# A change to a kernel

A Trainium2 kernel in Tile. Each change is traced through the code before it is run; then its result is given, and at the end why.

## The inputs

From the reference program:

~~~python
D_MODEL = 1024
BATCH = 1
SEQ = 1024
DEPTH = 2
GRID_W = 64
CTX_LEN = 256
N_EVEN = (DEPTH + 1) // 2
N_ODD = DEPTH // 2
D_FF = -(-8 * D_MODEL // (3 * 256)) * 256
RMS_EPS = 1e-6
FOURIER_CH = D_MODEL // 2
FOURIER_GROUPS = 4
FOURIER_GDIM = FOURIER_CH // FOURIER_GROUPS
HY_CH = D_MODEL - FOURIER_CH
HY_ORDER = 2
HY_SHORT = 3
HY_BANDS = 16
HY_EMB = 1 + 2 * HY_BANDS
HY_FILTER_HID = 64
HY_FAST_DECAY = 0.3
HY_SLOW_DECAY = 1.5
HY_DECAY_TARGET = 1e-2
AB_IN = FOURIER_CH + (HY_ORDER + 1) * HY_CH
NA_HEADS = 16
NA_HEAD_DIM = D_MODEL // NA_HEADS
NA_KH_MAX = 8
NA_KW = 16
NA_QCOLS = NA_KW
NA_KCOLS = 2 * NA_KW
kernel_name = "hybrid_fnet_hyena_natten_dit"
_drawn_inputs = setup_inputs
def setup_inputs(seed: int = 0) -> dict:
    key = jax.random.key(seed)
    ks = jax.random.split(key, 26)
    D = D_MODEL
    def nrm(k, shape, s):
        return jax.random.normal(k, shape, jnp.float32) * s
    return {
        "x": nrm(ks[0], (BATCH, SEQ, D), 1.0),
        "c": nrm(ks[1], (BATCH, D), 1.0),
        "ctx": nrm(ks[2], (BATCH, CTX_LEN, D), 1.0),
        "c_ctx": nrm(ks[3], (D,), 1.0),
        "ada_w": nrm(ks[4], (DEPTH, D, 6 * D), 0.5 * D ** -0.5),
        "ada_b": nrm(ks[5], (DEPTH, 6 * D), 0.02),
        "norm1_g": 1.0 + nrm(ks[6], (DEPTH, D), 0.02),
        "norm2_g": 1.0 + nrm(ks[7], (DEPTH, D), 0.02),
        "ffn_w_gate": nrm(ks[8], (DEPTH, D, D_FF), D ** -0.5),
        "ffn_w_up": nrm(ks[9], (DEPTH, D, D_FF), D ** -0.5),
        "ffn_w_down": nrm(ks[10], (DEPTH, D_FF, D), D_FF ** -0.5),
        "ab_w_in": nrm(ks[11], (N_EVEN, D, AB_IN), D ** -0.5),
        "ab_w_out": nrm(ks[12], (N_EVEN, FOURIER_CH + HY_CH, D), D ** -0.5),
        "hy_conv_w": nrm(ks[13], (N_EVEN, HY_SHORT, (HY_ORDER + 1) * HY_CH), HY_SHORT ** -0.5),
        "hy_conv_b": nrm(ks[14], (N_EVEN, (HY_ORDER + 1) * HY_CH), 0.02),
        "hy_f_w1": nrm(ks[15], (N_EVEN, HY_EMB, HY_FILTER_HID), HY_EMB ** -0.5),
        "hy_f_b1": nrm(ks[16], (N_EVEN, HY_FILTER_HID), 0.02),
        "hy_f_freq": 1.0 + nrm(ks[17], (N_EVEN, HY_FILTER_HID), 0.02),
        "hy_f_w2": nrm(ks[18], (N_EVEN, HY_FILTER_HID, HY_FILTER_HID), HY_FILTER_HID ** -0.5),
        "hy_f_b2": nrm(ks[19], (N_EVEN, HY_FILTER_HID), 0.02),
        "hy_f_w3": nrm(ks[20], (N_EVEN, HY_FILTER_HID, 2 * HY_ORDER * HY_CH), HY_FILTER_HID ** -0.5),
        "hy_bias": nrm(ks[21], (N_EVEN, HY_ORDER, HY_CH), 0.5),
        "na_w_qkv": nrm(ks[22], (N_ODD, D, 3 * D), D ** -0.5),
        "na_w_out": nrm(ks[23], (N_ODD, D, D), D ** -0.5),
        "na_rpb": nrm(ks[24], (N_ODD, NA_HEADS, 2 * NA_KH_MAX - 1, 2 * NA_KW - 1), 0.1),
        "final_g": 1.0 + nrm(ks[25], (D,), 0.02),
    }
def setup_inputs(seed=0):
    import zlib
    import numpy as np
    out = dict(_drawn_inputs(seed))
    spreads = {}
    factors = {'norm1_g': 8.0,
     'norm2_g': 6.653,
     'hy_conv_b': 8.0,
     'hy_f_w1': 3.333,
     'hy_f_b1': 8.0,
     'hy_f_freq': 8.0,
     'hy_f_w2': 2.947,
     'hy_f_b2': 8.0,
     'hy_f_w3': 3.165,
     'na_rpb': 8.0,
     'final_g': 2.813}
    for name, (base, spread) in spreads.items():
        noise = np.random.default_rng([zlib.crc32(name.encode()), seed]).standard_normal(out[name].shape)
        drawn = base * np.exp(spread * noise) if base else spread * noise
        out[name] = __import__('jax').numpy.asarray(drawn.astype(out[name].dtype))
    for name, factor in factors.items():
        out[name] = (out[name] * factor).astype(out[name].dtype)
    return out
~~~

## The kernel

This version passes the check below. Parts that the changes do not touch are left out, as marked.

~~~python
import math
from contextlib import ExitStack, nullcontext
import numpy as np
import concourse.bass as bass
import concourse.tile as tile
from concourse import mybir
from concourse.masks import make_identity
F32 = mybir.dt.float32
F32R = mybir.dt.float32r
F16 = mybir.dt.float16
BF16 = mybir.dt.bfloat16
AF = mybir.ActivationFunctionType
# ... lines 13 to 15 left out
P = 128
D = 1024
KB = D // P
# ... lines 19 to 50 left out
def hyena_consts(L):
    f = np.float32
    H = L // 2
    nb = H // P
# ... lines 55 to 75 left out
    kes = ke.copy()
# ... lines 77 to 99 left out
    nb = H // P
# ... lines 101 to 116 left out
    _, c, s, _ = fourier_consts(LAT)
# ... lines 118 to 122 left out
    _, c, s, _ = fourier_consts(CTX)
# ... lines 124 to 162 left out
class Builder:
# ... lines 164 to 192 left out
    def G(self, dt=F32, w=512):
        return self.pg.tile([P, w], dt, tag="g", name=self.nm("g"))
# ... lines 195 to 203 left out
        return self.PQ() if self.pk >= 6 else self.pp.tile([P, 512], F32, tag="ps", name=self.nm("ps"))
    def PP(self):
        return self.pp.tile([P, 512], F32, tag="ps", name=self.nm("ps"))
# ... lines 207 to 216 left out
    def ldr(self, out, in_):
        self.last_ldr = self.nc.gpsimd.dma_start(out, in_).ins
    def tap(self, name, ap):
        if self.taps is not None and name in self.taps:
# ... lines 221 to 223 left out
    def mm(self, o, l, r, st, sp):
        self.nc.tensor.matmul(o, l, r, start=st, stop=sp)
    def split(self, src, hi, lo, pool=False):
        nc = self.nc
        self.last_hi = nc.scalar.copy(hi, src).ins
# ... lines 229 to 236 left out
    def pair3(self):
        self.p3 = (getattr(self, "p3", 0) + 1) % 3
        tags = ("ws", "ws") if self.p3 == 0 else ("wh", "wl")
        return [self.shifted(g, n) for g, n in zip(tags, ("wh", "wl"))]
    def weights(self, src, w=1024, cut=False, keep=None, wide=False, load=None):
        st = self.S4() if wide else self.pw.tile([P, 1024], F32, tag="ws", name=self.nm("ws"))
# ... lines 243 to 249 left out
    def mat(self, w, dt=F32R):
        self.mk ^= 1
        return self.pw.tile([P, w], dt, tag=("wh", "wl")[self.mk], name=self.nm("mat"))
    def cmat(self, w, src, view=None, small=False, shift=False):
        if small:
            st, m = self.S2(F16), self.S2(F32R, w)
            self.ld(view(st[:, :w]) if view else st[:, :w], src)
            self.nc.scalar.copy(m, st[:, :w])
            return m
        st = self.pw.tile([P, w], F16, tag="ws", name=self.nm("cs"))
        self.ld(view(st) if view else st, src)
        if shift:
            self.mk ^= 1
            m = self.shifted(("wh", "wl")[self.mk], "mat", w)
        else:
            m = self.mat(w)
        self.nc.scalar.copy(m, st)
        return m
    def lin(self, wh, wl, off, ks, x, pcs, view=lambda x: x):
        acc = {pc: self.PS() for pc in pcs}
        n = len(ks)
        for i, kb in enumerate(ks):
            sl = slice(off + i * P, off + (i + 1) * P)
            for w, part in ((wh, 0), (wh, 1), (wl, 0)):
                for pc in pcs:
                    self.mm(acc[pc][:, :WID[pc]], w[:, sl], view(x.ap(part, kb, pc)),
                            i == 0 and w is wh and part == 0, i == n - 1 and w is wl)
        return acc
    def new_act(self, pcs=PCS, wide=True, blocks=range(KB)):
        act = Act()
        for pc in (0, 1):
            for b in blocks if pc in pcs else ():
                if wide:
                    t = self.S4(F32R)
                    act.put(0, b, pc, t[:, :512])
                    act.put(1, b, pc, t[:, 512:])
                else:
                    act.put(0, b, pc, self.S2(F32R))
                    act.put(1, b, pc, self.S2(F32R))
        if 2 in pcs:
            bl = list(blocks)
            for i in range(0, len(bl), 2):
                for part in (0, 1):
                    t = self.S2(F32R)
                    for j in range(2):
                        act.put(part, bl[i + j], 2, t[:, j * 256:(j + 1) * 256])
        return act
    def new_half(self, act, keys):
        w = WID[keys[0][1]]
        t = self.S4(F16, 2048) if w == 512 else self.S2(F16, 1024)
        for k in range(4):
            b, pc = keys[k // 2]
            act.put(k % 2, b, pc, t[:, k * w:(k + 1) * w])
    def weights16(self, src, scale, w=1024, cut=False, load=None):
        st = self.pw.tile([P, 1024], F32, tag="ws", name=self.nm("ws"))
        hi, lo = (self.pw.tile([P, 1024], F16, tag=g, name=self.nm(g)) for g in ("wh", "wl"))
        (load or self.ld)(st.rearrange("p (n k) -> p n k", n=4) if cut else st[:, :w], src)
        self.half_split(st[:, :w], scale, hi[:, :w], lo[:, :w])
        return hi, lo
    def setup(self):
        nc, a = self.nc, self.a
        self.ident = self.C(P)
        make_identity(nc, self.ident)
        self.ones = self.C(P)
        nc.vector.memset(self.ones, 1.0)
        self.wcol = self.C(132)
        self.sums_of = self.C(72)
        self.eps = self.C(1)
        nc.vector.memset(self.eps, EPS)
        self.mask = self.C(4)
        self.ld(self.mask, a["mask"])
        self.gs = self.C(40)
        self.ld(self.gs, a["gs"])
    def ada_begin(self):
        nc, a = self.nc, self.a
        self.ada = {(l, c): self.C(48) for l in (0, 1) for c in (0, 1)}
        self.adab = self.C(96)
        self.ld(self.adab, a["ada_b"])
    def ada_first(self):
        nc, a = self.nc, self.a
        cond = self.C(16)
# ... lines 331 to 348 stand in the diff
            sl = slice(m * 8, m * 8 + 8)
            for c in (0, 1):
                t = self.ada[(0, c)]
                nc.vector.tensor_tensor(t[:, sl], col[:, 0:16].rearrange("p (n c) -> p c n", c=2)[:, c],
                                        self.adab[:, sl], ADD)
                if m == 1:
                    nc.vector.scalar_tensor_tensor(t[:, sl], t[:, sl], 1.0, self.gs[:, 0:8], op0=ADD, op1=MUL)
    def load_cond(self, conds=(0, 1), wide=True):
        self.cond, self.condw = [], []
        for nme in [("c", "c_ctx")[i] for i in conds]:
            t = self.S4() if wide else None
            self.condw.append(t)
            t = [t[:, :512], t[:, 512:]] if wide else [self.S2(), self.S2()]
            for j, x in enumerate(t):
                self.ld(x, self.a[nme][:, j * 512:(j + 1) * 512].partition_broadcast(P))
                self.nc.scalar.activation(x, x, AF.Silu)
            self.cond.append(t)
    def ada_group(self, l, m, conds, where):
        nc, a = self.nc, self.a
        for nb in range(m * 8, m * 8 + 8):
            if where == "s2":
                st = [self.S2(), self.S2()]
                for j in (0, 1):
                    self.ld(st[j], a["ada_w"][l, nb, :, j * 512:(j + 1) * 512])
            else:
                t = self.mat(1024, F32) if where == "mat" else self.S4()
                (self.ldr if where == "s4" else self.ld)(t, a["ada_w"][l, nb])
                st = [t[:, :512], t[:, 512:]]
            for c in reversed(conds):
                col = self.ada[(l, c)][:, nb:nb + 1]
                if where != "s2":
                    o = t if c == 0 else self.T(BF16, 1024)
                    nc.vector.tensor_tensor_reduce(o, t, self.condw[c], 1.0, 0.0, MUL, ADD, col)
                    continue
                half = self.pt.tile([P, 2], F32, tag="ah", name=self.nm("ah"))
                for j in (0, 1):
                    o = st[j] if c == 0 else self.T()
                    nc.vector.tensor_tensor_reduce(o, st[j], self.cond[c][j], 1.0, 0.0, MUL, ADD,
                                                   half[:, j:j + 1])
                nc.vector.tensor_tensor(col, half[:, 0:1], half[:, 1:2], ADD)
            yield
        sl = slice(m * 8, m * 8 + 8)
        for c in conds:
            t = self.ada[(l, c)]
            nc.vector.tensor_tensor(t[:, sl], t[:, sl], self.adab[:, l * 48 + m * 8:l * 48 + m * 8 + 8], ADD)
            if m in (1, 4):
                g = (0 if m == 1 else 2) + l
                nc.vector.scalar_tensor_tensor(t[:, sl], t[:, sl], 1.0, self.gs[:, g * 8:g * 8 + 8], op0=ADD, op1=MUL)
    def ada_col(self, l, pc, m, b):
        return self.ada[(l, 1 if pc == 2 else 0)][:, m * 8 + b:m * 8 + b + 1]
    def square(self, x, b, pc):
        nc = self.nc
        w = WID[pc]
        t = self.TK()
        nc.scalar.activation(t[:, :w], x, AF.Square)
        if pc not in self.sq:
            self.sq[pc] = [t[:, :w]]
        else:
            acc = self.sq[pc][0]
            nc.vector.tensor_tensor(acc, acc, t[:, :w], ADD)
    def rms_begin(self, pc, accs=None, c0=0):
        nc = self.nc
        n = WID[pc] // P
        accs = accs or self.sq.pop(pc)
        ps = self.PS() if self.banks == 8 else self.PQ()
        for j in range(n):
            sl = slice(c0 + j * P, c0 + (j + 1) * P)
            for i, acc in enumerate(accs):
                self.mm(ps[:, 2 * j:2 * j + 1], acc[:, sl], self.ones[:, 0:1], i == 0, i == len(accs) - 1)
        c = self.pt.tile([P, 16], F32, tag="st", name=self.nm("st"))
        nc.scalar.activation(c[:, :n], ps[:, :2 * n].rearrange("p (n k) -> p n k", k=2)[:, :, 0], AF.Sqrt,
                             scale=1.0 / D, bias=self.eps)
        nc.vector.reciprocal(c[:, :n], c[:, :n])
        return c
    def rms_end(self, pc, c, copy=True):
        nc = self.nc
        w = WID[pc]
        t = self.T()
        for j in range(w // P):
            nc.scalar.mul(t[:, j * P:(j + 1) * P], self.ident, c[:, j:j + 1])
        ps = self.PS() if self.banks == 8 else self.PQ()
        self.mm(ps[:, :w], self.ones, t[:, :w], True, True)
        if copy:
            nc.scalar.copy(t[:, :w], ps[:, :w])
# ... lines 433 to 456 left out
    def norm(self, h, pcs, l, m, act):
        for pc, r in zip(pcs, self.rms(pcs)):
            for b in range(KB):
                self.norm_block({b: h.ap(0, b, pc)}, b, pc, l, m, act, r)
    def filter_mlp(self):
# ... lines 462 to 489 left out
        for sq, c0, cw in (("l", 0, 512), ("c", 512, 128)):
            ta, tb = self.S2(F32R, cw), self.S2(F32R, cw)
            cs = slice(c0, c0 + cw)
            nc.scalar.copy(ta[0:64], x[0:64, cs])
            nc.vector.tensor_tensor(ta[64:128], x[0:64, cs], ta[0:64].bitcast(F32), SUB)
            nc.scalar.copy(tb[64:128], x[64:128, cs])
# ... lines 496 to 498 left out
        self.ldr(self.sgn, a["sgn"][:, :512])
        self.alt = self.C(4, F32R)
        self.ldr(self.alt, a["sgn"][:, 512:516])
# ... lines 502 to 506 left out
        nb = 4 if sq == "l" else 1
# ... lines 508 to 542 left out
        nb = 4 if sq == "l" else 1
# ... lines 544 to 562 left out
        ps = self.PS()
# ... lines 564 to 572 left out
    def filter_spectrum(self, sq, o, raw):
        nc, a = self.nc, self.a
        nb = 4 if sq == "l" else 1
# ... lines 576 to 582 left out
        nc.scalar.copy(fh[0][0:1, :], re[0:1, :])
# ... lines 584 to 586 left out
        alt, one = self.alt[:, 2:4], self.alt[0:1, 0:2]
# ... lines 588 to 607 left out
        for i in (0, 1, 2, 3):
# ... lines 609 to 631 left out
            for fb in range(nb):
# ... lines 633 to 636 left out
                nc.scalar.copy(t, accs[fb])
# ... lines 638 to 642 left out
        for _ in tot:
# ... lines 644 to 661 left out
    def in_proj(self, u, fill):
# ... lines 663 to 671 left out
        sums, cols = self.sums_of, self.wcol
# ... lines 673 to 693 left out
        for k, nb in enumerate(order):
            stage(k + 3)
            halves(k + 1)
            acc = self.lin(*ready.pop(k), 0, range(KB), u, PCS)
# ... lines 698 to 732 left out
    def hy_forward(self, sq, o):
        nc, a = self.nc, self.a
        PS, T = (self.PS, self.T) if sq == "l" else (self.PQ, self.T)
        nb = 4 if sq == "l" else 1
# ... lines 737 to 739 left out
        for b in range(nb):
            for s in (0, 1):
                ps = PS()
                for cb in range(4):
                    nc.tensor.transpose(ps[:, cb * P:(cb + 1) * P], ab[cb][:, s * H + b * P:s * H + (b + 1) * P],
                                        self.ident)
# ... lines 746 to 750 left out
        for cls in (0, 1):
            for fb in range(nb):
                spec = []
                for i, s in ((cls, cls), (2 + cls, 1 - cls)):
# ... lines 755 to 757 left out
                    for b in range(nb):
                        sl = slice(b * P, (b + 1) * P)
# ... lines 760 to 788 left out
    def hy_inverse(self, sq, o, y):
        nc, a = self.nc, self.a
        PS, T = (self.PS, self.T) if sq == "l" else (self.PQ, self.T)
        nb = 4 if sq == "l" else 1
# ... lines 793 to 797 left out
        for h in range(H // hw):
# ... lines 799 to 805 left out
            def product(part, fi, i, fb, cb):
                kind, cls = (0, i) if i < 2 else (1, i - 2)
                cs = slice(cb * P, (cb + 1) * P)
                for f in range(fb, min(fb + 2, nb)):
                    m = ms[(i, fb)][:, (f % 2) * 512:(f % 2) * 512 + 512]
                    if nb == 4:
                        yh, yl = (q[:, (f % 2) * 512:(f % 2) * 512 + 512][:, cs] for q in Y[(kind, cls, f // 2)])
                        first, last = fi == 0 and f == 0, fi == 1 and f == nb - 1
                        sl = slice(part * 256, part * 256 + 256)
                    else:
                        yh, yl = (q[:, cs] for q in Y[(kind, cls, 0)])
                        first, last = fi == 0 and part == 0, fi == 1 and part == 1
                        sl = slice(0, 256)
# ... lines 819 to 887 left out
    def channels(self, prs, cg, nb, PS):
        outs = []
        for src, off, nbk in ((prs[0], 0, nb), (prs[1], 128, nb), (prs[2], 0, 1)):
            dh, dl = self.S2(F32R, nbk * P), self.S2(F32R, nbk * P)
            for b0 in range(0, nbk, 2):
                bs = range(b0, min(b0 + 2, nbk))
                ps = PS()
                for b in bs:
                    o = ps[:, (b - b0) * 256:(b - b0) * 256 + 256]
                    sl = slice(b * P, (b + 1) * P)
# ... lines 898 to 906 left out
    def fourier_load(self, sq):
        cg = self.S2(F32R)
        self.ldr(cg[:, :256], self.a["cg_" + sq][0])
        self.ldr(cg[:, 256:], self.a["cg_" + sq][1])
# ... lines 911 to 916 left out
        ps = PS()
# ... lines 918 to 932 left out
    def fourier_send(self, prs, cg, g):
        c = 0
        for parts in self.channels(prs, cg, 4, self.PS):
            for t in parts:
                w = t.shape[1]
                self.ldr(self.fd[g][:, c:c + w], t.bitcast(F32))
                c += w
        yield
    def fourier_out(self, oe, oo, raw, H, T):
# ... lines 942 to 944 left out
        nc.scalar.copy(so[:, :H], oo)
# ... lines 946 to 953 left out
    def fourier_l(self, y):
# ... lines 955 to 963 left out
        for i in (0, 1):
            for b in range(4):
                m = self.S4(F32R)
                self.ldr(m[:, :512], a["fc_l"][i, b, 0])
                self.ldr(m[:, 512:], a["fc_l"][i, b, 1])
# ... lines 969 to 971 left out
        for g in range(4):
            ae, ao, am = ops.pop(g)
            ye, yo = self.PS(), self.PS()
            for b in range(4):
                sl = slice(b * P, (b + 1) * P)
                m = mats[(0, b)]
                if b == 0:
                    for j, (xh, xl) in ((0, (ae[0][:, sl], ae[1][:, sl])), (1, am)):
                        c0 = slice(j * 256, j * 256 + 256)
                        c1 = slice(512 + j * 256, 512 + j * 256 + 256)
# ... lines 982 to 1001 left out
    def fourier_c(self, y):
# ... lines 1003 to 1005 left out
        for i in range(3):
            m = self.S2(F32R)
            self.ldr(m[:, :256], a["fc_c"][i, 0])
            self.ldr(m[:, 256:], a["fc_c"][i, 1])
# ... lines 1010 to 1031 left out
    def out_proj(self, wname, y, groups, h, l, m, after, fill):
        nc, a = self.nc, self.a
        todo = [nb for pcs in groups for nb in range(KB)]
# ... lines 1035 to 1039 left out
        for pcs in groups:
            for nb in range(KB):
                wh, wl = ready.pop(0)
                fetch()
                acc = self.lin(wh, wl, 0, range(KB), y, pcs)
# ... lines 1045 to 1064 left out
    def operand_scale(self, l, m, conds):
# ... lines 1066 to 1070 left out
        for c in conds:
            for k in (0, 1):
                j = 2 * c + k
                sl = slice((m + k) * 8, (m + k) * 8 + 8)
# ... lines 1075 to 1092 left out
    def qkv_sums(self):
# ... lines 1094 to 1096 left out
        src += [a[n][b] for n in ("wq", "wk", "w_out2") for b in range(KB)]
        for l, i in ((0, 0), (1, 0), (1, 1)):
            src += [a[n][l, 2 * i + k] for n in ("gate", "up") for k in (0, 1)]
        for j, k in enumerate((32, 33, 34, 35, *range(32), *range(36, 44))):
            t = self.S4()
            self.ldr(t, src[k])
# ... lines 1103 to 1133 left out
        ps = self.PS()
# ... lines 1135 to 1140 left out
    def scale_cols(self, sums, cols, k, n=1):
        nc = self.nc
        ps = self.over_partitions(sums.rearrange("p (i k) -> p i k", i=n))
# ... lines 1144 to 1161 left out
    def wino_second(self, h, l, m, r):
# ... lines 1163 to 1166 left out
        def out(key, j, src):
            hi, lo = self.pair((key, j))
            nc.scalar.copy(hi, src)
# ... lines 1170 to 1212 left out
    def wino_weights(self, key, done=None, half=None):
# ... lines 1214 to 1224 left out
        else:
            st = [self.pw.tile([P, 1024], F32, tag="ws", name=self.nm("ws")), self.S4()]
# ... lines 1227 to 1251 left out
    def wino_steps(self, w, tile, ctile=None):
        nc = self.nc
        def prod(ps, a, b, first):
            for j in range(4):
                (wh, wl), (xh, xl) = w[a], self.X[(b, j)]
                sl = slice(j * P, (j + 1) * P)
                for x, y in ((wh, xh), (wh, xl), (wl, xh)):
                    nc.tensor.matmul(ps, x[:, sl], y, start=first and j == 0 and x is wh and y is xh,
                                     stop=j == 3 and x is wl, skip_group_check=True)
        def snap(ps, tile=tile):
            t = tile()
            nc.scalar.copy(t, ps)
# ... lines 1264 to 1295 left out
    def ffn(self, l, u, h, hs, second, after, keep=None, begun={}):
# ... lines 1297 to 1303 left out
        def sums(i):
# ... lines 1305 to 1316 left out
            for k, x in (("S1", a22), ("S2", a11), ("S3", a21), ("S4", a12)):
                self.ldr(sops[i][k], x)
# ... lines 1319 to 1321 left out
        if u is not None:
            for fb in range(NFB):
# ... lines 1324 to 1327 left out
                ga = self.lin(gh, gl, 0, range(KB), u, (2,))[2]
                ua = self.lin(uh, ul, 0, range(KB), u, (2,))[2]
# ... lines 1330 to 1332 left out
                self.ldr(hidc[fb // 2][:, fb % 2], t[:, :256])
# ... lines 1334 to 1339 left out
        def finish(i, gate):
# ... lines 1341 to 1352 left out
            for k, t in zip(BOPS, (b11, b21, t2, t1, b12, b22, t4)):
                self.ldr(bops[i][k], t)
# ... lines 1355 to 1363 left out
        for i in range(n2):
# ... lines 1365 to 1370 left out
            if g is None:
                g = Steps(self.wino_steps(w, self.G))
# ... lines 1373 to 1400 left out
            t = self.G()
# ... lines 1402 to 1416 left out
        big, sw, sh, both, inv = dc[:, 0:2], dc[:, 2:3], dc[:, 3:4], dc[:, 4:5], dc[:, 5:6]
# ... lines 1418 to 1427 left out
    def down(self, l, scales, bops, sops, hidc, hs, h, todo, after, keep):
# ... lines 1429 to 1432 left out
        sw, sh, both, gcol = scales
        def operands(asrc, bsrc, last):
# ... lines 1435 to 1438 left out
            if last:
                hi, lo = self.S4(F32R), self.S4(F32R)
                nc.scalar.activation(hi[:, :512], fa, AF.Copy, scale=both)
                nc.scalar.copy(hi[:, 512:], fb)
# ... lines 1443 to 1450 left out
        def prods(acc, ops, j, c0, c1, first, last):
            hi, lo = ops
            sl = slice(j * P, (j + 1) * P)
            xs = slice(512 + c0, 512 + c1)
            for k, (x, y) in enumerate(((hi, hi), (hi, lo), (lo, hi))):
                m = nc.tensor.matmul(acc[j][:, c0:c1], x[:, sl], y[:, xs], start=first and k == 0, stop=last and k == 2,
                                     skip_group_check=True)
            return m.ins
        def load_h(nbs, pc):
            for nb in nbs:
                if pc < 2 or nb % 2 == 0:
                    t = self.S2()
                    if pc < 2:
                        self.ldr(t, hs[nb][:, pc * 512:pc * 512 + 512])
                        h.put(0, nb, pc, t)
                    else:
                        for k in (0, 1):
                            self.ldr(t[:, k * 256:k * 256 + 256], hs[nb + k][:, 1024:])
# ... lines 1469 to 1485 left out
        sets = [[self.PP() for _ in range(4)], [self.PP(), self.PP(), self.PQ(), self.PQ()]]
# ... lines 1487 to 1530 left out
        if l == 0:
# ... lines 1532 to 1534 left out
            acc = [self.PP() for _ in range(4)]
            for kb in range(NFB):
                hook(kb)
                if kb in (4, 8, 12, 16):
                    load_h((kb // 2 - 2, kb // 2 - 1), 2)
                t = self.S2(F32R)
                f = t[:, 256:].bitcast(F32)
                with self.follow(self.last_ldr):
                    self.ldr(f, hidc[kb // 2][:, kb % 2])
                self.split(f, t[:, :256], t[:, 256:])
                f = self.pw.tile([P, 1024], F32, tag="ws", name=self.nm("ws")) if kb % 3 < 2 else self.S4()
                wh, wl = self.pair1()
                self.ld(f.rearrange("p (r k) -> p r k", r=2), w[kb].rearrange("r p k -> p r k"))
                self.split(f, wh, wl)
                for nb in range(KB):
                    o = acc[nb // 2][:, nb % 2 * 256:nb % 2 * 256 + 256]
                    with self.follow(end):
                        for k, (x, c) in enumerate(((wh, 0), (wh, 256), (wl, 0))):
                            m = nc.tensor.matmul(o, x[:, nb * P:(nb + 1) * P], t[:, c:c + 256],
                                                 start=kb == 0 and k == 0 and nb % 2 == 0,
                                                 stop=kb == NFB - 1 and k == 2, skip_group_check=True)
                    end = m.ins
            for nb in range(KB):
# ... lines 1558 to 1563 left out
    def halves_ahead(self):
        self.halves = {}
        self.first_scales(1)
        for b in range(KB):
            for n in ("wk", "wq"):
# ... lines 1569 to 1572 left out
                self.ldr(d, t)
                yield
        for b in range(KB):
# ... lines 1576 to 1579 left out
            self.ldr(d, t)
            yield
        nc = self.nc
        for i in (0, 1):
            for m in (0, 1):
# ... lines 1585 to 1593 left out
                self.ldr(d[0], t)
                def op(k, x):
                    t = self.S2(F16, 1024)
                    self.half_split(x, scale, t[:, :512], t[:, 512:])
                    self.ldr(d[1 + k, :, :1024], t)
# ... lines 1599 to 1622 left out
        for _ in range(3):
# ... lines 1624 to 1629 left out
    def values(self, u):
# ... lines 1631 to 1633 left out
        for tbs in ((0, 1, 2, 3), (4, 5, 6, 7, 8, 9)):
            for ch in range(2):
                acc = {tb: self.PS() for tb in tbs}
                for kp in range(4):
                    wh, wl = self.weights16(a["wv"][ch, kp], self.wscale["wv"])
                    with self.follow(self.end if kp == 0 else None):
                        for tb in tbs:
                            pc, off = (2, (tb - 8) * P) if tb >= 8 else (tb // 4, (tb % 4) * P)
                            for j in (0, 1):
                                kb = 2 * kp + j
                                xh, xl = (u.ap(p, kb, pc)[:, off:off + P] for p in (0, 1))
                                h, lo = (w[:, j * 512:(j + 1) * 512] for w in (wh, wl))
                                self.mm(acc[tb], xh, h, kb == 0, False)
                                self.mm(acc[tb], xh, lo, False, False)
                                self.mm(acc[tb], xl, h, False, kb == KB - 1)
                    yield
                for tb in tbs:
                    t = self.T()
                    nc.scalar.copy(t, acc[tb])
# ... lines 1653 to 1665 left out
    def attn_prep(self, pr, u):
# ... lines 1667 to 1670 left out
        def lin(wh, wl, pc, acc, view=lambda x: x):
            acc[pc] = self.PQ()
            for kb in range(KB):
                for w, part in ((wh, 0), (wh, 1), (wl, 0)):
                    self.mm(acc[pc][:, :WID[pc]], w[:, kb * P:(kb + 1) * P], view(u.ap(part, kb, pc)),
                            kb == 0 and w is wh and part == 0, kb == KB - 1 and w is wl)
# ... lines 1677 to 1704 left out
        for pc in (0, 1, 2):
# ... lines 1706 to 1712 left out
            for hd in (0, 1):
                own, other = slice(hd * 64, hd * 64 + 64), slice(64 - hd * 64, 128 - hd * 64)
                dst = kk[hd][:, pc * 512:pc * 512 + w] if pc < 2 else kc[:, hd * 256:hd * 256 + 256]
                if pc < 2:
                    nc.scalar.copy(dst[own], acc[pc][own, :w])
# ... lines 1718 to 1723 left out
        for pc in (0, 1):
# ... lines 1725 to 1730 left out
            for hd in (0, 1):
                own, other = slice(hd * 64, hd * 64 + 64), slice(64 - hd * 64, 128 - hd * 64)
# ... lines 1733 to 1735 left out
                for t in (qh, ql):
                    self.ldr(t[other].bitcast(F32), t[own].bitcast(F32))
# ... lines 1738 to 1772 left out
        for _ in prep:
            pass
    def attn_item(self, head, hd, hf, c0, qs, kk, kc, vt, osb, out):
# ... lines 1776 to 1779 left out
        for i in (0, 1):
            c = c0 + i
            b = self.G(F32, 384)
            self.ldr(b, a["bias"][head, hf, c])
# ... lines 1784 to 1808 left out
        if turned:
            lies, t = self.S2(F16, 1024), self.S2(F16, 1024)
            nc.scalar.copy(lies[:, :512], pc)
# ... lines 1812 to 1814 left out
        for k, src, n in ((1, bias[0], 3), (0, pc, 4), (2, bias[1], 3)):
# ... lines 1816 to 1818 left out
            for j in range(n):
                nc.tensor.transpose(ps[:, j * P:(j + 1) * P], src[:, j * P:(j + 1) * P], self.ident)
            t = self.S2(F16, 1024)
            w = n * P
            nc.scalar.copy(t[:, :w], ps[:, :w])
# ... lines 1824 to 1844 left out
        both = o[:, :130].rearrange("p (i c) -> p i c", c=65)
# ... lines 1846 to 1851 left out
    def attn_out(self, pr, hf, osb):
        nc = self.nc
        ps = self.PS()
        for c in range(4):
            nc.tensor.transpose(ps[:, c * P:(c + 1) * P], osb[:, c * P:(c + 1) * P], self.ident)
        t = self.TK(F16, 1024)
        nc.scalar.copy(t[:, :512], ps)
        nc.vector.tensor_tensor(t[:, 512:], ps, t[:, :512], SUB)
        self.ldr(self.od[pr][hf], t)
    def load_x(self, pc):
        a = self.a
        if pc == 2:
            tiles = []
            for i in range(4):
                t = self.S2()
                self.ld(t, a["ctx_t"][i])
                tiles += [t[:, :256], t[:, 256:]]
            return tiles
        tiles = []
        for b in range(KB):
            t = self.S2()
            self.ld(t, a["x_t"][b][:, pc * 512:pc * 512 + 512])
            tiles.append(t)
        return tiles
    def run(self):
        nc, a = self.nc, self.a
        self.setup()
        self.ada_begin()
        raws = {sq: ({}, {}) for sq in ("l", "c")}
        def weave(main, *others):
            for _ in main:
                for g, n in others:
                    for _ in range(n):
                        next(g, None)
        def drain(g):
            for _ in g:
                pass
        xs, rs = {}, {}
        def norms():
            rows = []
            for i in (8, 9, 0, 1, 2, 3, 4, 5, 6, 7):
                rows.append((i, self.S4()))
                self.ld(rows[-1][1], a["x_row"][i])
            yield
            sq = self.C(10)
            with self.follow(self.last_hi):
                for i, t in rows:
                    nc.scalar.activation(t, t, AF.Square, accum_out=sq[:, i:i + 1])
            nc.scalar.activation(sq, sq, AF.Sqrt, scale=1.0 / D, bias=self.eps)
            nc.vector.reciprocal(sq, sq)
            yield
            for pc in PCS:
                w = WID[pc]
                t = self.T()
                for j in range(w // P):
                    i = OFF.get(pc, LAT) // P + j
                    nc.scalar.mul(t[:, j * P:(j + 1) * P], self.ident, sq[:, i:i + 1])
                ps = self.PS()
                self.mm(ps[:, :w], self.ones, t[:, :w], True, True)
                rs[pc] = self.S2()
                nc.scalar.copy(rs[pc][:, :w], ps[:, :w])
            yield
            x = {}
            def load(b, pc):
                if pc < 2:
                    x[(b, pc)] = self.S2()
                    self.ld(x[(b, pc)], a["x_t"][b][:, pc * 512:pc * 512 + 512])
                elif b % 2 == 0:
                    t = self.S2()
                    self.ld(t, a["ctx_t"][b // 2])
                    x[(b, 2)], x[(b + 1, 2)] = t[:, :256], t[:, 256:]
            seq = [(b, 2) for b in range(KB)] + [(b, pc) for b in range(KB) for pc in (0, 1)]
            ahead = 6
            for b, pc in seq[:ahead]:
                load(b, pc)
            yield
            for k, (b, pc) in enumerate(seq):
                if pc == 0:
                    self.new_half(u, ((b, 0), (b, 1)))
                elif pc == 2 and b % 2 == 0:
                    self.new_half(u, ((b, 2), (b + 1, 2)))
                if k + ahead < len(seq):
                    load(*seq[k + ahead])
                self.norm_half(x[(b, pc)], b, pc, u, rs[pc], self.u0col)
                yield
        u = Act()
        ng = norms()
        mlp, fr = self.filter_mlp(), self.filter_raw("l", raws["l"], (0,))
        next(mlp)
        ada1 = self.ada_first()
        next(ada1)
# ... lines 1943 to 1949 stand in the diff
        for i, _ in enumerate(fr):
            next(ada1, None)
            if i in (0, 4):
                next(ng)
        drain(ada1)
        self.u0col, self.usi = self.operand_scale(0, 0, (0, 1))
        fr = self.filter_raw("l", raws["l"], (1,))
        for i, _ in enumerate(self.filter_spectrum("l", 0, raws["l"][0])):
            if i >= 2:
                next(fr, None)
            if i >= 11:
                next(ng)
        weave(self.filter_spectrum("l", 1, raws["l"][1]), (ng, 1))
        drain(ng)
        self.load_cond()
        ada = (x for m in (2, 3, 4, 5) for x in self.ada_group(0, m, (0, 1), "s4l"))
        filt = (x for g in (self.filter_raw("c", raws["c"]), self.filter_spectrum("c", 0, raws["c"][0]),
                            self.filter_spectrum("c", 1, raws["c"][1])) for x in g)
        for i in range(8):
            self.tap(f"u{i}", u.ap(0, i, 0))
        self.in_proj(u, ((filt, 1), (ada, 2)))
        drain(ada)
        for _ in filt:
            pass
        self.banks = 6
        self.Y = {}
        y = Act()
        def ctx_chain():
            y.t.update(self.new_act(pcs=(2,), blocks=range(4)).t)
            yield from self.fourier_c(y)
            yield from self.hy_forward("c", 0)
            yield from self.hy_inverse("c", 0, None)
            y.t.update(self.new_act(pcs=(2,), blocks=range(4, 8)).t)
            yield from self.hy_forward("c", 1)
            yield from self.hy_inverse("c", 1, y)
        cc = ctx_chain()
        def every(g, n):
            for i, _ in enumerate(g):
                if i % n == n - 1:
                    next(cc, None)
        every(self.hy_forward("l", 0), 99)
        every(self.hy_inverse("l", 0, None), 2)
        every(self.hy_forward("l", 1), 2)
        y.t.update(self.new_act(pcs=(0, 1), wide=False, blocks=range(4, 8)).t)
        fl = self.fourier_l(y)
        for i, _ in enumerate(self.hy_inverse("l", 1, y)):
            if i % 2: next(cc, None)
            if i in (4, 12):
                next(fl)
        drain(cc)
        self.banks = 8
        drain(fl)
        self.banks = 6
        for b in range(8):
            self.tap(f"yl{b}", y.ap(0, b, 0))
            self.tap(f"yc{b}", y.ap(0, b, 2))
        h = Act()
        u = None
        def load_h(pcs):
            for pc in pcs:
                for b, t in enumerate(self.load_x(pc)):
                    h.put(0, b, pc, t)
        uf = Act()
        hs0 = [self.DR([P, 1280]) for _ in range(KB)]
        hs1 = [self.DR([P, 1280]) for _ in range(KB)]
        def spill(h, hs, pcs):
            for pc in pcs:
                for b in range(KB):
                    self.ldr(hs[b][:, pc * 512:pc * 512 + WID[pc]], h.ap(0, b, pc))
        rest = []
        def after1(pcs):
            spill(h, hs0, pcs)
            if 0 in pcs:
                uf.t.update(self.new_act(pcs=(2,)).t)
                rs = self.rms(pcs)
                for b in range(KB):
                    self.norm_block({b: h.ap(0, b, 2)}, b, 2, 0, 3, uf, rs[0])
                load_h((1,))
                self.ucol, self.usi = self.operand_scale(0, 3, (0, 1))
                self.first_scales(0)
# ... lines 2030 to 2038 left out
        hd = [self.DR([P, LAT]) for _ in range(KB)]
        def after2(pc):
# ... lines 2041 to 2044 left out
            for b in range(KB):
# ... lines 2046 to 2056 left out
        for i, _ in enumerate(self.values(u1)):
# ... lines 2058 to 2063 left out
        def load_o(b, pcs, load=None):
            if 0 in pcs:
                ot[b] = self.S4(F16, 2048)
            for pc in pcs:
                t = ot[b][:, pc * 1024:pc * 1024 + 1024]
                (load or self.ldr)(t, self.od[b][pc])
# ... lines 2070 to 2074 left out
        def load_h2(nb, pc):
            t = self.S2()
            self.ldr(t, hd[nb][:, pc * 512:pc * 512 + 512])
# ... lines 2078 to 2080 left out
        def first_part(pc):
            for nb in range(KB):
                wh, wl = (self.pw.tile([P, 1024], F16, tag=g, name=self.nm(g)) for g in ("wh", "wl"))
                for k, x in enumerate((wh, wl)):
                    (self.ld if pc else self.ldr)(x[:, :768], self.halves[("w_out2", nb)][:, k * 1024:k * 1024 + 768])
                acc = self.PQ() if pc == 0 else self.PS()
                for kb in range(6):
                    if pc == 0 and nb == 0:
                        load_o(kb, (0,), self.ld)
                        yield 1
                    if pc == 0 and nb == 2:
                        load_o(kb, (1,), self.ld)
                    if kb == 2:
                        load_h2(nb, pc)
                    for w, part in ((wh, 0), (wh, 1), (wl, 0)):
                        self.mm(acc, w[:, kb * P:(kb + 1) * P], by_row(o.ap(part, kb, pc)),
                                kb == 0 and w is wh and part == 0, kb == 5 and w is wl)
# ... lines 2098 to 2115 left out
        for i, _ in enumerate(first_part(1)):
# ... lines 2117 to 2124 left out
        def scale_out(pc, r):
            w = WID[pc]
            n = 512 // w
            for b0 in range(0, KB, n):
                t = self.G()
# ... lines 2130 to 2133 left out
                (self.ldr if pc == 0 or b0 % 4 else self.ld)(
# ... lines 2135 to 2138 left out
        def after4(pc):
# ... lines 2140 to 2146 left out
            nc.scalar.activation(sq[:, c0:c0 + 256], h4.ap(0, KB - 1, pc), AF.Square)
            yield from scale_out(pc, self.rms_end(pc, self.rms_begin(pc, [self.sq[1][0], sq], c0), False))
        begun = {(0, 0): self.wino_begin(1, 0, 0, self.G)}
# ... lines 2150 to 2152 left out
        begun[(1, 0)] = self.wino_begin(1, 1, 0, self.G, self.TK)
        begun[(1, 1)] = self.wino_begin(1, 1, 1, self.TK, self.S2)
        self.ffn(1, None, h4, hs1, self.wino_second(h2, 1, 3, r1), after4, begun=begun)
def host_layout(i):
    f = {k: np.asarray(v) for k, v in i.items()}
    o = {}
    o["x_t"] = f["x"][0].T.reshape(KB, P, LAT)
# ... lines 2160 to 2163 left out
    o["ada_k"] = f["ada_w"][0, :, :2 * D].reshape(KB, P, 2, D).transpose(2, 0, 1, 3)
    o["cond"] = np.stack([f["c"].reshape(KB, P), f["c_ctx"].reshape(KB, P)], axis=1).transpose(2, 0, 1).reshape(P, 16)
# ... lines 2166 to 2195 left out
    for hf in range(2):
        for r in range(8):
            row = 8 * hf + r
            rs = min(max(row - 4, 0), 8)
            for c in range(4):
                for w in range(16):
                    qc = 16 * c + w
                    ws = min(max(qc - 8, 0), 48)
                    for kr in range(rs, rs + 8):
                        c0 = (kr - 4 * hf) * 32 + ws - KSTART[c]
                        dc = ws - qc + 15
                        bias[:, hf, c, r * 16 + w, c0:c0 + 16] = rpb[:, kr - row + 7, dc:dc + 16]
    o["bias"] = bias
    return {k: _f32(v) for k, v in o.items()}
def kernel(**inputs):
# ... lines 2211 to 2219 left out
    out = nc.dram_tensor("out_t", (KB, P, LAT), F32, kind="ExternalOutput").ap()
# ... lines 2221 to 2226 left out
~~~

## The check

Each version is built for the chip and then run in the instruction-level simulator with its race detector on. The run must end, and the outputs must be finite and agree with the reference within bounds. A version can fail by a data race, a semaphore race, a deadlock, NaN or inf, wrong values, a read of memory that it has not written, or a refusal by the build. The simulator fills memory that was never written with NaN and refuses most reads of bytes that still belong to an earlier tile. Tile gives a tile its slot at its first write; tiles of one tag take their slots in the order in which the code first writes them, while other ready work may be reordered; a deadlock over slots is found when the kernel is built.

## Change 1, to the kernel above

~~~diff
--- before.py
+++ after.py
@@ -331,18 +331,23 @@
         self.ld(cond, a["cond"])
         nc.scalar.activation(cond, cond, AF.Silu)
         yield
+        ps = self.PP()
+        for kb in range(KB):
+            ws = [self.mat(1024, F32) for _ in range(2)]
+            for m in (0, 1):
+                self.ldr(ws[m], a["ada_k"][m, kb])
+            for m in (0, 1):
+                for j in (0, 1):
+                    q = 32 * (2 * m + j)
+                    nc.tensor.matmul(ps[q:q + 2, :], cond[:, 2 * kb:2 * kb + 2], ws[m][:, j * 512:(j + 1) * 512],
+                                     start=kb == 0, stop=kb == KB - 1, skip_group_check=True)
+            yield
         for m in (1, 0):
-            ps = [self.PP(), self.PP()]
-            for kb in range(KB):
-                w = self.mat(1024, F32)
-                self.ldr(w, a["ada_k"][m, kb])
-                for j in (0, 1):
-                    self.mm(ps[j][0:2, :], cond[:, 2 * kb:2 * kb + 2], w[:, j * 512:(j + 1) * 512], kb == 0, kb == KB - 1)
-                yield
             col = self.PS()
             for j in (0, 1):
+                q = 32 * (2 * m + j)
                 row = self.G()
-                nc.scalar.copy(row[0:2, :], ps[j][0:2, :])
+                nc.scalar.copy(row[0:2, :], ps[q:q + 2, :])
                 for k in range(4):
                     nb = 4 * j + k
                     self.mm(col[:, 2 * nb:2 * nb + 2], row[0:2, k * P:(k + 1) * P], self.ident[0:2, 0:2], True, True)
@@ -1943,7 +1948,7 @@
         next(fr)
         next(ng)
         drain(mlp)
-        for _ in range(8):
+        for _ in range(4):
             next(ada1)
         with self.tc.issue_after(self.clamp), self.tc.issue_after(self.sin):
             next(fr)
~~~

### Trace

1. The hunks.
- Hunk 1 (`ada_first`): the two passes over `m`, each with two `self.PP()` tiles, become one `kb` loop with a single `ps = self.PP()` ([128, 512] fp32, tag "ps", one bank). Each trip takes two `self.mat(1024, F32)` tiles (tags "wh"/"wl"), issues two `ldr`, and issues four matmuls into `ps[q:q + 2, :]` with q = 0, 32, 64, 96. The evacuating `nc.scalar.copy` reads `ps[q:q + 2, :]`. The `yield` inside the `m` loop is gone.
- Hunk 2 (`run`): the first block of `next(ada1)` calls drops from 8 to 4.

2. Indices. `o["ada_k"]` is reshaped to (KB, P, 2, D) and transposed (2, 0, 1, 3), so its shape is (2, 8, 128, 1024). `ada_k[m, kb]` is [128, 1024] and fills a whole `ws[m]`. `cond[:, 2 * kb:2 * kb + 2]` gives columns 0:2 at kb = 0, 8:10 at kb = 4 and 14:16 at kb = 7, all inside `self.C(16)`. Both m use the same `cond` slice, because `cond` is laid out (p, kb, c) with c the two conditionings and does not depend on m. The writer's q is `32 * (2 * m + j)`: (0,0)→0, (0,1)→32, (1,0)→64, (1,1)→96. The reader uses the same formula, so each copy reads the group that holds columns `j * 512` onward of modulation m.

3. Do four open groups in one bank clear each other's bits? At kb = 0 all four matmuls carry `start=True`. The Trainium skill, PSUM — Partial Sum Buffer, states that a first matmul clears the written-bits over the whole bank but only on the 32-partition quadrants it writes, and that groups in different quadrants of one bank are independent. With M = 2, each matmul writes one quadrant.
- kb = 0: q = 0 clears quadrant 0 and sets columns 0:512. q = 32 clears quadrant 1 only and leaves quadrant 0 set. q = 64 and q = 96 behave the same way on quadrants 2 and 3.
- kb = 4: no start flag, the bits are set, and all four add.
- kb = 7: the last addend arrives with `stop=True`.
The page warns that disjoint partitions within one quadrant are not enough. The stride 32 in `q = 32 * (2 * m + j)` gives each group a quadrant of its own, so each sum holds its eight addends.

4. Are the new outputs legal? Each output is 512 fp32 columns, 2 KiB, exactly one bank. The Trainium skill, TensorE: Matmul & The Clock Gate, states that the output's start partition is the column tile position and may be 0, 32, 64 or 96. All four q values are in that set. The page's XBUS note carries a remark about an unsupported quadrant 3. The same page says that the `xbus_sel` field left the matmul instruction on trn2, and it measures a 4×4 row-and-column packing whose four column tiles include 96. The remark therefore does not rule out q = 96. Operands are fp32 in SBUF, both starting at partition 0 with K = 128. `skip_group_check=True` is passed, which is the argument that the interleaved groups in `down` and `wino_steps` also carry; the bits themselves were settled in step 3.

5. Do the four matmuls collide in the bank? `cond` and `ws[m]` span partitions 0 to 127, so all four use one full row tile and differ only in column tile. The PSUM rule on two TensorE writes forbids different row tiles in one bank at once and allows different column tiles on disjoint partitions. Partitions 0:2, 32:34, 64:66 and 96:98 are disjoint. The four copies out are all on ScalarE, come after the last matmul in the code, and read the same tile, so Tile's dependency on `ps` orders them behind the writes.

6. Is the moved read legal and written? `nc.scalar.copy(row[0:2, :], ps[q:q + 2, :])` reads only the two partitions and 512 columns that the group wrote, so no unwritten PSUM bytes are touched. For q > 0 the input starts at partition q and the output at 0. Both starts are quadrant boundaries, and each operand has its own start address in the encoding. The printed `nc.vector.tensor_tensor(ta[64:128], x[0:64, cs], ...)` shows such a shift on VectorE. For ScalarE from PSUM the Trainium skill does not say more. `row[0:2]` stays at partition 0, which matches `self.ident[0:2, 0:2]` in the following matmul.

7. Slots of "wh"/"wl". `self.mk ^= 1` alternates tags, so each trip takes one "wh" tile and one "wl" tile. Both are written by `ldr` and read by matmuls before the `yield`, so nothing is held across a yield. Trip kb + 1 waits only on matmuls that stand earlier in the code. Even one slot per tag suffices: two tags, two live tiles. The total stays at 16 `mat` calls, so the parity of `mk` after `ada_first` is unchanged. If an interleaved generator toggles `mk` between trips, the pair is still one of each tag. The two `ldr` DMAs write different tiles, and each matmul waits for its own tile.

8. Slots of "ps". Before, two banks were held over eight yields, twice. Now one bank is held over eight yields, and then stays live while `col = self.PS()` is taken for m = 1 and m = 0. The peak is `ps` plus two `col` tiles, three at most; the old code held two `ps` tiles plus `col`. The readers of `col` stand inside the same `m` trip. Each `row = self.G()` is consumed by four matmuls at once.

9. Counting yields. The new generator has 1 + 8 = 9 yields. `next(ada1)` takes the first. The four bare calls run kb = 0 to 3, with no StopIteration. The loop `next(ada1, None)` runs kb = 4 to 7 on trips i = 0 to 3 and the whole tail on i = 4, if `fr` has that many trips; otherwise `drain(ada1)` finishes it. `if i in (0, 4): next(ng)` is unchanged. `operand_scale(0, 0, (0, 1))` follows the drain, so both `self.ada[(0, c)]` slices 0:8 and 8:16 are written before it reads them. The body of `filter_raw` is left out, so its own holding of "ps" and "g" slots at trip 4 cannot be counted.

10. Weighing. The accumulation flags close on the quadrant stride. Slots and yields close on the counts, with PSUM pressure no higher than before. What remains uncertain is the builder's acceptance of an fp32 output at partition 96 and of the shifted ScalarE copy; no printed line shows a refusal. The riskiest new access is the four started groups sharing one bank, closed by `q = 32 * (2 * m + j)`. The forecast is that this version passes, with a build refusal as the next most likely outcome.

Verdict before the run: it passes the check (chance of passing: 77 in 100).

### Result

The version passed the check. It also gave the right result on a Trainium2 chip.

## Why change 1 passed

A near version failed with a data race:

~~~text
PsumBankConflict: PSUM bank conflict (core 0): PE WRITE(ps_111_347) and the earlier PE WRITE(ps_111_347) both use PSUM bank 4, partitions 0-31, and nothing orders them: the earlier instruction is PE instruction #68 and engine PE is only synchronized with PE instructions through #64. PSUM collision: two Tensor Engine matmuls from different row tiles (stationary operands at SBUF partitions 64 and 96, tiling mode 32x128) write the same PSUM bank quadrant (partitions 0-127 and 0-127) without ordering. The PE array runs different row tiles of one tiling mode concurrently; on trn2 this is NRT error 1004 (PSUM_COLLISION) at 4 or more fp32 columns per matmul and silently wrong sums at 1-2 columns.
[cut]
~~~

From that version to this one:

~~~diff
--- before.py
+++ after.py
@@ -343,13 +343,13 @@
                                      start=kb == 0, stop=kb == KB - 1, skip_group_check=True)
             yield
-        row = self.G()
         for m in (1, 0):
             col = self.PS()
             for j in (0, 1):
-                q = slice(32 * (2 * m + j), 32 * (2 * m + j) + 2)
-                nc.scalar.copy(row[q, :], ps[q, :])
+                q = 32 * (2 * m + j)
+                row = self.G()
+                nc.scalar.copy(row[0:2, :], ps[q:q + 2, :])
                 for k in range(4):
                     nb = 4 * j + k
-                    self.mm(col[:, 2 * nb:2 * nb + 2], row[q, k * P:(k + 1) * P], self.ident[q, q], True, True)
+                    self.mm(col[:, 2 * nb:2 * nb + 2], row[0:2, k * P:(k + 1) * P], self.ident[0:2, 0:2], True, True)
             sl = slice(m * 8, m * 8 + 8)
             for c in (0, 1):
~~~

The riskiest place is the evacuation, where four results sit at PSUM partitions 0, 32, 64 and 96 and each feeds four small matmuls into one `col` bank.

The near version kept each result on its own partitions: `row[q, :]`, then `row[q, k * P:(k + 1) * P]` against `self.ident[q, q]`. A matmul's row tile follows its operands' start partition (the Trainium skill, TensorE: Matmul & The Clock Gate). For m = 1 that gives rows 64 (j = 0) and 96 (j = 1), the two partitions in the message. Both write `col` from partition 0, columns 0:8 and 8:16 of one bank, so `ps_111_347` is likely that `col`.

The rule is in the message and in the Trainium skill, PSUM — Partial Sum Buffer: different row tiles of one tiling mode may not write one bank × quadrant unordered. They agree, down to silently wrong sums at 1-2 columns; these matmuls write 2. The near version on a chip: not run.

`nc.scalar.copy(row[0:2, :], ps[q:q + 2, :])` prevents this. It moves every result to partition 0, so all eight matmuls into `col` use `row[0:2, ...]` and `self.ident[0:2, 0:2]`, one row tile. The four open groups in `ps` hold because `q = 32 * (2 * m + j)` gives each its own quadrant.

The trace in hindsight. Steps 3 and 5 decided the shared `ps` bank. Step 6 reached the protecting line but read `row[0:2]` only as matching `self.ident[0:2, 0:2]`; the row-tile test of step 5 was never applied to the matmuls into `col`, where the near version failed. Step 9 left open what the left-out `filter_raw` holds and how many trips `fr` has; step 4 noted only that `skip_group_check=True` also stands in `down` and `wino_steps`, not what it permits. The build and the chip run settle both doubts of step 10: the fp32 output at partition 96 and the ScalarE copy from PSUM partition q to SBUF partition 0 both work here.

To carry over. When results are packed into PSUM quadrants, check the matmuls that consume them too: small-K matmuls of one tiling mode whose operands start at different SBUF partitions are different row tiles and must not write one bank × quadrant unordered.
